# Two transformer layers with conv, compressed attention, gated linear attention and FFNs

A Trainium2 kernel in raw Bass, and a series of changes to it. Each change is traced through the code, then its result is given.

The kernel keeps one queue object per engine: `Line.do` appends an instruction with the semaphore counts it must wait for and returns its own count, and `emit` later writes the waits and increments. `bound` freezes the closure of every function given to `Line.do` when it is queued, so loop variables keep the value of their own pass. Weights stream as units through `RAW` slots into `HI` and `LO` parts, and `stationary` and `moving` form each product from three F32R matmuls. PSUM tiles are wrapped in `Bank`, whose `free` list names the readers that the next matmul into the bank must wait for. ScalarE and VectorE empty the banks, while the Pool queue, where each `do` is chained to the `do` before it, builds constants and issues small DMAs.

## The inputs

The reference program's inputs, by name, type and shape:

~~~text
x: float32 [1, 256, 1024]
w_in: float32 [1, 1024, 6192]
conv_w: float32 [1, 3, 512]
w_conv_out: float32 [1, 512, 1024]
cmp_pos_k: float32 [1, 32, 64]
cmp_w1_k: float32 [1, 2048, 256]
cmp_w2_k: float32 [1, 256, 64]
cmp_pos_v: float32 [1, 32, 64]
cmp_w1_v: float32 [1, 2048, 256]
cmp_w2_v: float32 [1, 256, 64]
w_attn_out: float32 [1, 1024, 1024]
w_o: float32 [1, 1024, 1024]
g_mix: float32 [1, 1024]
g_ffn: float32 [1, 1024]
w_gate: float32 [1, 1024, 2816]
w_up: float32 [1, 1024, 2816]
w_down: float32 [1, 2816, 1024]
g_final: float32 [1024]
attn_norm_g_2: float32 [1, 1024]
w_in_2: float32 [1, 1024, 2576]
q_norm_g_2: float32 [1, 64]
k_norm_g_2: float32 [1, 64]
lambda_vecs_2: float32 [1, 4, 64]
da_subln_g_2: float32 [1, 128]
rel_bias_2: float32 [32, 4]
gla_gate_w_2: float32 [1, 16, 128]
gla_gate_b_2: float32 [1, 128]
gla_norm_g_2: float32 [1, 64]
pool_w_2: float32 [1, 4, 64, 64]
pool_scale_2: float32 [1, 256]
w_out_2: float32 [1, 1024, 1024]
ffn_norm_g_2: float32 [1, 1024]
w_gate_2: float32 [1, 1024, 2816]
w_up_2: float32 [1, 1024, 2816]
w_down_2: float32 [1, 2816, 1024]
~~~

## The kernel

This version passes the check below. Parts that the changes do not touch are left out, as marked.

~~~python
import math
import types
import numpy as np
from contextlib import ExitStack
import concourse.bass as bass
from concourse import mybir
F32 = mybir.dt.float32
F32R = mybir.dt.float32r
BF16 = mybir.dt.bfloat16
ALU = mybir.AluOpType
ACT = mybir.ActivationFunctionType
AX = mybir.AxisListType
S = 256
DM = 1024
DFF = 2816
NH = 16
EPS = 1e-6
NEG = -1.0e30
SLOT = 2048
NRAW, NSPL, AHEAD = 4, 3, 2
NCH = 20
class Line:
    def __init__(self, sem, chained=False):
        self.sem, self.items, self.n, self.chained = sem, [], 0, chained
    def do(self, fn, *after):
        if self.chained and self.n:
            after = (*after, (self.sem, self.n))
        self.n += 1
        self.items.append((bound(fn), flat(after), self.sem, 1))
        return (self.sem, self.n)
    def dma(self, out, in_, mark, *after):
        mark[1] += 16
        self.items.append((lambda e: e.dma_start(out, in_), flat(after), mark[0], 16))
        return (mark[0], mark[1])
    def wait(self, *after):
        self.items.append((None, flat(after), None, 0))
    def emit(self, eng):
        seen = {}
        for fn, after, sem, by in self.items:
            for s, v in after:
                if seen.get(s.name, 0) < v:
                    eng.wait_ge(s, v)
                    seen[s.name] = v
            if fn is not None:
                fn(eng).then_inc(sem, by)
def bound(fn):
    cells = tuple(types.CellType(c.cell_contents) for c in fn.__closure__ or ())
    return types.FunctionType(fn.__code__, fn.__globals__, fn.__name__, fn.__defaults__, cells)
def flat(after):
    out = []
    for a in after:
        if isinstance(a, list):
            out += flat(a)
        elif a is not None:
            out.append(a)
    return out
class Bank:
    def __init__(self, t):
        self.t, self.free = t, []
    def __getitem__(self, k):
        return self.t[k]
class Unit:
    pass
def program(nc, A, out):
    ctx = ExitStack()
    with ctx:
        def sb(name, shape, dt=F32):
            return ctx.enter_context(nc.sbuf_tensor(name, shape, dt))
        def pb(name, shape, dt=F32):
            return Bank(ctx.enter_context(nc.psum_tensor(name, shape, dt)))
        def sem(name):
            return ctx.enter_context(nc.semaphore(name))
        X = sb("X", [128, 2, DM])
        TOK = sb("TOK", [128, 2, DM])
        GB = sb("GB", [128, 2, DM])
        AH = sb("AH", [128, NCH, S], F32R)
        AL = sb("AL", [128, NCH, S], F32R)
        RAW = [sb(f"RAW{i}", [128, SLOT]) for i in range(NRAW)]
        HI = [sb(f"HI{i}", [128, SLOT], F32R) for i in range(NSPL)]
        LO = [sb(f"LO{i}", [128, SLOT], F32R) for i in range(NSPL)]
        QT = sb("QT", [128, 2, 4, S])
        KT = sb("KT", [128, 2, 2, S])
        VV = sb("VV", [128, 2, 2, S])
        PR = sb("PR", [128, 4, S])
        PT = sb("PT", [128, 2, 512])
        SGC = sb("SGC", [128, 8, S])
        SGA = sb("SGA", [128, 8, S])
        UP = sb("UP", [128, 2, 272])
        CG = sb("CG", [128, 2, S])
        TMP = sb("TMP", [128, 2, 512])
        ident = sb("ident", [128, 128])
        identb = sb("identb", [128, 128], BF16)
        maskf = sb("maskf", [128, 256], BF16)
        maskc = sb("maskc", [128, 2, 32])
        gmask = sb("gmask", [128, 64])
        VT = sb("VT", [128, 48])
        VR = sb("VR", [48, 128])
        W2K = sb("W2K", [128, 2, 128])
        W2V = sb("W2V", [128, 2, 64])
        HT = sb("HT", [128, 2, 2, 60])
        KC = sb("KC", [128, 4, 32])
        GATE = sb("GATE", [128, 2, 3, 16])
        SM = sb("SM", [128, 8, 16])
        ST = sb("ST", [128, 32])
        CST = sb("CST", [128, 512])
        OH = sb("OH", [33, 384])
        RB = VV[0:33, :, :, :].rearrange("p a b c -> p (a b c)")[:, 0:512].rearrange("p (h n) -> p h n", h=4)
        REL = sb("REL", [32, 4])
        GS = sb("GS", [128, 320])
        LV = sb("LV", [128, 4, 64])
        GW = sb("GW", [16, 128])
        PW = sb("PW", [128, 2, 64])
        M = [pb(f"M{i}", [128, 512]) for i in range(3)]
        S2 = pb("S2", [128, 1024])
        T2 = [pb(f"T{i}", [128, 512]) for i in range(2)]
        OB = pb("OB", [128, 512])
        s_pe, s_act, s_dve, s_pool = sem("s_pe"), sem("s_act"), sem("s_dve"), sem("s_pool")
        pe, act, dve, pool, sp = Line(s_pe), Line(s_act), Line(s_dve), Line(s_pool, chained=True), Line(None)
        raw_mark = [[sem(f"s_raw{i}"), 0] for i in range(NRAW)]
        def mark(name):
            return [sem(name), 0]
        x_in = [sp.dma(X[:, t, :], A["x"][0, t * 128:(t + 1) * 128, :], mark(f"s_x{t}")) for t in range(2)]
        gb_mark = [mark("s_gb0"), mark("s_gb1")]
        def load_gain(i, src, *after):
            return pool.dma(GB[:, i, :], src.partition_broadcast(128), gb_mark[i], *after)
        g_mix = load_gain(0, A["g_mix"][0, :])
        def small(name, dst, src):
            return pool.dma(dst, src, mark("s_" + name))
        ident0 = pool.do(lambda e: e.memset(ident[:, :], 0.0))
        ident0b = pool.do(lambda e: e.memset(identb[:, :], 0.0))
        t_id = pool.do(lambda e: e.affine_select(out=ident[:, :], in_=ident[:, :], compare_op=ALU.not_equal, fill=1.0,
                                                 base=0, pattern=[[-1, 128]], channel_multiplier=1), ident0)
        t_idb = pool.do(lambda e: e.affine_select(out=identb[:, :], in_=identb[:, :], compare_op=ALU.not_equal,
                                                  fill=1.0, base=0, pattern=[[-1, 128]], channel_multiplier=1), ident0b)
        rows = [small("cw", VR[0:12, :], A["conv_w"][0].rearrange("k (c p) -> (k c) p", p=128)),
                small("pk", VR[12:28, :], A["cmp_pos_k"][0].rearrange("(l a) d -> l (a d)", a=2)),
                small("pv", VR[28:44, :], A["cmp_pos_v"][0].rearrange("(l a) d -> l (a d)", a=2)),
                small("ps", VR[44:46, :], A["pool_scale_2"][0, :].rearrange("(c p) -> c p", p=128)),
                small("gb", VR[46:47, :], A["gla_gate_b_2"])]
        mf0 = pool.do(lambda e: e.memset(maskf[:, :], 0.0))
        t_mf = pool.do(lambda e: e.affine_select(out=maskf[:, 128:256], in_=maskf[:, 128:256], compare_op=ALU.is_ge,
                                                 fill=NEG, base=0, pattern=[[-1, 128]], channel_multiplier=1), mf0)
        mc0 = pool.do(lambda e: e.memset(maskc[:, :, :], 0.0))
        t_mc = pool.do(lambda e: e.affine_select(out=maskc[:, :, :], in_=maskc[:, :, :], compare_op=ALU.is_ge,
                                                 fill=NEG, base=-31, pattern=[[128, 2], [-16, 32]],
                                                 channel_multiplier=1), mc0)
        kc0 = pool.do(lambda e: e.memset(KC[:, :, :], 0.0))
        VB = SGA[:, 4:8, :]
        cmp_used = []
        vc0 = pool.do(lambda e: e.memset(VB, 0.0))
        up0 = pool.do(lambda e: e.memset(UP[:, :, 0:2], 0.0))
        w2 = [small("w2a", W2K[:, :, 0:64], A["cmp_w2_k"][0].rearrange("(t p) n -> p t n", p=128)),
              small("w2b", W2K[:, :, 64:128], A["cmp_w2_k"][0].rearrange("(t p) n -> p t n", p=128)),
              small("w2c", W2V[:, :, :], A["cmp_w2_v"][0].rearrange("(t p) n -> p t n", p=128))]
        g_ffn = load_gain(1, A["g_ffn"][0, :])
        gm0 = pool.do(lambda e: e.memset(gmask[:, :], 1.0))
        t_gm = [pool.do(lambda e, h=h: e.affine_select(out=gmask[h * 64:h * 64 + 64, :], in_=gmask[h * 64:h * 64 + 64, :],
                                                       compare_op=ALU.is_ge, fill=0.0, base=0, pattern=[[1, 64]],
                                                       channel_multiplier=-1), gm0) for h in range(2)]
# ... lines 160 to 171 left out
        def cols(w, c0, n):
            units.append((w.rearrange("(t p) n -> p t n", p=128)[:, :, c0:c0 + n], w.shape[0] // 128, n))
        def wrows(w, k0):
            units.append((w.rearrange("(t p) n -> p t n", p=128)[:, k0:k0 + 2, :], 2, w.shape[1]))
        def ffn_units(g, u, d):
            for lo, hi in ((0, 6), (6, 11)):
                for i in range(lo, hi):
                    cols(g, 256 * i, 256)
                    cols(u, 256 * i, 256)
                for i in range(lo, hi):
                    wrows(d, 2 * i)
        w1 = A["w_in"][0]
        QO, KO, GBO = 1536, 2560, 4096
# ... lines 185 to 222 left out
        def load(i):
            src, nk, n = units[i]
            k = i % NRAW
            dst = RAW[k][:, 0:nk * n].rearrange("p (t n) -> p t n", t=nk)
            before = [made[i - NRAW].hi_done, made[i - NRAW].lo_done] if i >= NRAW else []
            if len(src.shape) == 4:
                for h in range(2):
                    t = sp.dma(dst[:, :, 128 * h:128 * h + 128], src[:, :, h, :], raw_mark[k], before)
            else:
                t = sp.dma(dst, src, raw_mark[k], before)
            loaded.append(t)
# ... lines 234 to 259 left out
        def unit():
            i = taken[0]
            taken[0] += 1
            while len(made) <= min(i + AHEAD, len(units) - 1):
                split(len(made))
            return made[i]
        def stationary(u, pick, dst, ch, after, kt0=0, first=True, last=True, acts=None, nk=None):
            nk = nk or u.nk
            def fn(e):
                for t in range(nk):
                    if acts is None:
                        ah, al = AH[:, ch + kt0 + t, :], AL[:, ch + kt0 + t, :]
                    else:
                        ah, al = acts(kt0 + t)
                    for n, (w, a) in enumerate(((u.hi, ah), (u.hi, al), (u.lo, ah))):
                        i = e.matmul(dst, pick(w[:, t, :]), a, start=(first and t == 0 and n == 0),
                                     stop=(last and t == nk - 1 and n == 2))
                return i
            u.used = pe.do(fn, u.ready, after)
            return u.used
        def moving(u, c0, n, dst, ch, tt, after, kt0=0, first=True, last=True):
            def fn(e):
                for t in range(u.nk):
                    ah = AH[:, ch + kt0 + t, tt * 128:tt * 128 + 128]
                    al = AL[:, ch + kt0 + t, tt * 128:tt * 128 + 128]
                    for k, (a, w) in enumerate(((ah, u.hi), (ah, u.lo), (al, u.hi))):
                        i = e.matmul(dst, a, w[:, t, c0:c0 + n], start=(first and t == 0 and k == 0),
                                     stop=(last and t == u.nk - 1 and k == 2))
                return i
            u.used = pe.do(fn, u.ready, after)
            return u.used
        def cut(c):
            return lambda w: w[:, 128 * c:128 * c + 128]
        turn = [0]
        def main():
            turn[0] += 1
            return M[turn[0] % 3]
        tturn = [0]
        def tbank():
            tturn[0] += 1
            return T2[tturn[0] % 2]
        def rstd(t, dep, tag, src):
            c = ST[:, t:t + 1]
            a = act.do(lambda e: e.activation(TOK[:, t, :], src, ACT.Square, accum_out=c), dep)
            b = dve.do(lambda e: e.tensor_scalar(ST[:, 2 + t:3 + t], c, 1.0 / DM, EPS, ALU.mult, ALU.add), a)
            d = act.do(lambda e: e.activation(ST[:, 4 + t:5 + t], ST[:, 2 + t:3 + t], ACT.Sqrt), b)
            return dve.do(lambda e: e.reciprocal(ST[:, 6 + t:7 + t], ST[:, 4 + t:5 + t]), d)
        def split_bank(b, c0, t, ready, before=None):
            v = b[:, :].rearrange("p (c q) -> p c q", c=4)
            hi = AH[:, c0:c0 + 4, t * 128:t * 128 + 128]
            lo = AL[:, c0:c0 + 4, t * 128:t * 128 + 128]
            h = act.do(lambda e: e.activation(hi, v, ACT.Copy), ready, before)
            l = dve.do(lambda e: e.tensor_tensor(lo, v, hi, ALU.subtract), ready, h, before)
            b.free = [h, l]
            return [h, l]
        def turn_tokens(src, c0, t, nb, dep, before=None):
            done = []
            for b in range(nb):
                bk = tbank()
                def fn(e, b=b, bk=bk):
                    for j in range(4):
                        k = 4 * b + j
                        i = e.transpose(bk[:, 128 * j:128 * j + 128], src[:, 128 * k:128 * k + 128], ident[:, :])
                    return i
                p = pe.do(fn, dep, t_id, bk.free)
                done += split_bank(bk, c0 + 4 * b, t, p, before)
            return done
        def norm_chunks(gi, gdep, dep, before=None):
            done, stt = [], []
            rs = [rstd(t, dep[t], "", X[:, t, :]) for t in range(2)]
            for t in range(2):
                n = dve.do(lambda e, t=t: e.scalar_tensor_tensor(TOK[:, t, :], X[:, t, :], ST[:, 6 + t:7 + t],
                                                                 GB[:, gi, :], ALU.mult, ALU.mult), rs[t], gdep)
                stt.append(n)
                done += turn_tokens(TOK[:, t, :], 0, t, 2, n, before)
            return done, stt
        def split_chunk(ch, src, dep, before=None):
            h = act.do(lambda e: e.activation(AH[:, ch, :], src, ACT.Copy), dep, before)
            l = dve.do(lambda e: e.tensor_tensor(AL[:, ch, :], src, AH[:, ch, :], ALU.subtract), dep, h, before)
            return [h, l]
# ... lines 340 to 413 left out
        for kv in range(2):
            hi, lo, dep = xs[kv]
            bs = [main(), main()]
            for half in range(2):
                u = unit()
                for hc in range(2):
                    def acts(k, hi=hi, lo=lo):
                        return hi[:, 60 * k:60 * k + 60], lo[:, 60 * k:60 * k + 60]
                    p = stationary(u, cut(hc), bs[hc][:, 0:60], 0, [dep, bs[hc].free if half == 0 else None],
                                   kt0=8 * half, first=(half == 0), last=(half == 1), acts=acts)
                    if half == 1:
                        a = act.do(lambda e, kv=kv, hc=hc, b=bs[hc]: e.activation(
                            HT[:, kv, hc, :], b[:, 0:60], ACT.Gelu_apprx_tanh), p)
                        bs[hc].free = [a]
                        t_h.append(a)
        b = main()
        def cmp_k(e):
            for hc in range(2):
                i = e.matmul(b[:, 0:60], W2K[:, hc, :], HT[:, 0, hc, :], start=(hc == 0), stop=(hc == 1))
            return i
        p = pe.do(cmp_k, t_h, w2, b.free)
        t_kc = act.do(lambda e, b=b: e.activation(KC[:, :, 0:15], b[:, 0:60].rearrange("p (h n) -> p h n", h=4),
                                                  ACT.Copy), p, kc0)
        b.free = [t_kc]
        b = main()
        def cmp_v(e, b=b):
            for g in range(4):
                for hc in range(2):
                    i = e.matmul(b[0:15, 64 * g:64 * g + 64], HT[:, 1, hc, 15 * g:15 * g + 15], W2V[:, hc, :],
                                 start=(hc == 0), stop=(hc == 1))
            return i
        p = pe.do(cmp_v, t_h, w2, b.free)
        t_vc = [act.do(lambda e, b=b, j=j: e.activation(VB[32 * j:32 * j + 15, :, 64 * j:64 * j + 64],
                                                        b[0:15, 0:256].rearrange("p (g d) -> p g d", g=4), ACT.Copy),
                       p, vc0) for j in range(4)]
        b.free = [t_vc[-1]]
        attn_end = []
        def coef(den, gate, n, dep, dst):
            a = dve.do(lambda e: e.tensor_scalar(dst, den, 1e-30, None, ALU.max), dep)
            b2 = dve.do(lambda e: e.reciprocal(dst, dst), a)
            return dve.do(lambda e: e.tensor_tensor(dst, dst, gate, ALU.mult), b2)
        def attention():
            t_pr, t_ptr, t_pt_free = [], [], []
            last_o = {}
            for t in range(2):
                sc = S2[:, :].rearrange("p (a c j n) -> p a c j n", a=2, c=4, j=4)
                def fn(e, t=t, sc=sc):
                    for h in range(16):
                        c, half, j = h // 8, (h // 4) % 2, h % 4
                        r = slice(64 * half, 64 * half + 64)
                        i = e.matmul(sc[:, half, c, j, :], QT[r, c, j, t * 128:t * 128 + 128], KC[r, 2 * c + half, :],
                                     start=True, stop=True)
                    return i
                p = pe.do(fn, t_q, t_kc, S2.free)
                pr = PR[:, 0:2, :].rearrange("p a (h n) -> p (a h) n", n=32)
                for half in range(2):
                    for c in range(2):
                        mk = maskc[:, t, :].unsqueeze(1).to_broadcast([128, 4, 32])
                        a = dve.do(lambda e: e.tensor_tensor(pr[:, 8 * c + 4 * half:8 * c + 4 * half + 4, :],
                                                             sc[:, half, c, :, :], mk, ALU.add), p, t_mc, t_ptr)
                S2.free = [a]
                nm = SM[:, 0, :]
                a = dve.do(lambda e: e.tensor_reduce(nm, pr, AX.X, ALU.max), a)
                a = dve.do(lambda e: e.tensor_scalar(nm, nm, -1.0e29, None, ALU.max), a)
                a = dve.do(lambda e: e.tensor_tensor(pr, pr, nm.unsqueeze(2).to_broadcast([128, 16, 32]),
                                                     ALU.subtract), a)
                flatp = PR[:, 0:2, :].rearrange("p a b -> p (a b)")
                ex = act.do(lambda e: e.activation(flatp, flatp, ACT.Exp), a)
                den = SM[:, 1, :]
                d = dve.do(lambda e: e.tensor_reduce(den, pr, AX.X, ALU.add), ex)
                cf = coef(den, GATE[:, t, 0, :], 16, [d, t_gate], SM[:, 2, :])
                yield
                bk = tbank()
                def fn2(e, bk=bk):
                    for g in range(4):
                        i = e.transpose(bk[:, 128 * g:128 * g + 128], flatp[:, 128 * g:128 * g + 128], ident[:, :])
                    return i
                p = pe.do(fn2, ex, t_id, bk.free)
                t_ptr = [p]
                a = act.do(lambda e, bk=bk: e.activation(PT[:, 0, :], bk[:, :], ACT.Copy), p, t_pt_free)
                bk.free = [a]
                yield
                for hb in range(2):
                    def fn3(e, hb=hb):
                        for g in range(2 * hb, 2 * hb + 2):
                            i = e.matmul(OB[:, 256 * (g % 2):256 * (g % 2) + 256], PT[:, 0, 128 * g:128 * g + 128],
                                         VB[:, g, :], start=True, stop=True)
                        return i
                    p = pe.do(fn3, a, t_vc, OB.free)
                    t_pt_free = [p]
                    cmp_used.append(p)
                    o = TOK[:, t, 512 * hb:512 * hb + 512].rearrange("p (h d) -> p h d", h=8)
                    ob = OB[:, :].rearrange("p (h d) -> p h d", h=8)
                    cb = SM[:, 2, 8 * hb:8 * hb + 8].unsqueeze(2).to_broadcast([128, 8, 64])
                    z = dve.do(lambda e, o=o, ob=ob, cb=cb: e.tensor_tensor(o, ob, cb, ALU.mult), p, cf)
                    OB.free = [z]
                    last_o[t, 2 * hb] = last_o[t, 2 * hb + 1] = z
                yield
            n_step = 0
            for br in range(2):
                for g in range(4):
                    c, half = g // 2, g % 2
                    r = slice(64 * half, 64 * half + 64)
                    for t in range(2):
                        w = 128 * (t + 1)
                        sc = S2[:, 0:4 * w].rearrange("p (j n) -> p j n", j=4)
                        def fn(e, t=t, sc=sc, w=w, r=r, c=c, br=br):
                            for b2 in range(t + 1):
                                nh = 4 // (t + 1)
                                m = maskf[:, 256 - w:256].unsqueeze(1).to_broadcast([128, nh, w])
                                e.matmul(S2[:, 512 * b2:512 * b2 + 512].rearrange("p (j n) -> p j n", j=nh),
                                         identb[:, :], m, start=True, stop=False)
                                for j in range(nh * b2, nh * b2 + nh):
                                    i = e.matmul(sc[:, j, :], QT[r, c, j, t * 128:t * 128 + 128], KT[r, br, c, 0:w],
                                                 start=False, stop=(j == nh * b2 + nh - 1))
                            return i
# ... lines 530 to 541 left out
                        for kb in range(t + 1):
                            bk = tbank()
                            def fn2(e, bk=bk, kb=kb):
                                for j in range(4):
                                    i = e.transpose(bk[:, 128 * j:128 * j + 128], PR[:, j, 128 * kb:128 * kb + 128],
                                                    ident[:, :])
                                return i
# ... lines 549 to 557 left out
                        def fn3(e, t=t, g=g, br=br):
                            for j in range(4):
                                for kb in range(t + 1):
                                    i = e.matmul(OB[:, 64 * j:64 * j + 64], PT[:, kb, 128 * j:128 * j + 128],
                                                 VV[:, br, kb, 64 * g:64 * g + 64], start=(kb == 0), stop=(kb == t))
                            return i
# ... lines 564 to 659 left out
        for i in range(4):
            u = unit()
            for c in range(2):
                ch = 2 * i + c
                b = main()
                p = stationary(u, cut(c), b[:, 0:S], 12, [ot, b.free])
                a = dve.do(lambda e, b=b, ch=ch: e.tensor_tensor(SGA[:, ch, :], b[:, 0:S], SGA[:, ch, :], ALU.mult),
                           p, mix_gate[ch])
                b.free = [a]
                a = dve.do(lambda e, ch=ch: e.tensor_tensor(SGA[:, ch, :], SGA[:, ch, :], SGC[:, ch, :], ALU.add),
                           a, conv_out[ch])
                mix += split_chunk(ch, SGA[:, ch, :], a, nt_used)
        ACCB = [(S2, 0), (S2, 512), (T2[0], 0), (T2[1], 0)]
        def acc(t, h):
            bank, o = ACCB[2 * t + h]
            return bank[:, o:o + 512]
        def down(ch0, n, dep, first, last, kt_of):
            for i in range(n):
                u = unit()
                for t in range(2):
                    for h in range(2):
                        p = moving(u, 512 * h, 512, acc(t, h), ch0, t,
                                   [dep, S2.free, T2[0].free, T2[1].free] if (first and i == 0) else dep,
                                   kt0=kt_of(i), first=(first and i == 0), last=(last and i == n - 1))
                        marks[t] = p
        def add_residual(dep):
            done = []
            for t in range(2):
                two = []
                for h in range(2):
                    two.append(dve.do(lambda e, t=t, h=h: e.tensor_tensor(
                        X[:, t, 512 * h:512 * h + 512], acc(t, h), X[:, t, 512 * h:512 * h + 512], ALU.add), marks[t]))
                done.append(two)
            S2.free, T2[0].free, T2[1].free = [done[0]], [done[1]], [done[1]]
            return done
        marks = {}
        down(0, 4, mix, True, True, lambda i: 2 * i)
        xr = add_residual(None)
        def ffn(gi, gdep, dep, scratch):
            nt2, stt = norm_chunks(gi, gdep, dep, [marks[0], marks[1]])
            gate_bank, up_bank = [M[0], M[1]], [M[2], OB]
            sl = [[], [], [], []]
            ff = {}
            slot_use = {}
            for n, (lo, hi) in enumerate(((0, 6), (6, 11))):
                for i in range(lo, hi):
                    u = unit()
                    ga = []
                    for c in range(2):
                        b = gate_bank[c]
                        p = stationary(u, cut(c), b[:, 0:S], 0, [nt2, b.free])
                        k = (2 * i + c) % 4
                        ga.append(act.do(lambda e: e.activation(scratch[:, k, :], b[:, 0:S], ACT.Silu), p, sl[k]))
                        b.free = [ga[c]]
                    u = unit()
                    for c in range(2):
                        b = up_bank[c]
                        p = stationary(u, cut(c), b[:, 0:S], 0, [nt2, b.free])
                        k = (2 * i + c) % 4
                        a = dve.do(lambda e: e.tensor_tensor(scratch[:, k, :], b[:, 0:S], scratch[:, k, :],
                                                             ALU.mult), p, ga[c])
                        b.free = [a]
                        f = 2 * i + c
                        sl[k] = split_chunk(8 + f % 12, scratch[:, k, :], a, slot_use.get(f - 12))
                        ff[f] = sl[k]
                for i in range(lo, hi):
                    down(8, 1, [ff[2 * i], ff[2 * i + 1]], n == 0 and i == 0, i == 10, lambda _, i=i: (2 * i) % 12)
                    slot_use[2 * i] = slot_use[2 * i + 1] = marks[1]
            return add_residual(None), stt
        xr, stt = ffn(1, g_ffn, xr, SGC)
        g_at2 = load_gain(1, A["attn_norm_g_2"][0, :], stt)
        xf = []
        for t in range(2):
            r1 = rstd(t, xr[t], "", X[:, t, :])
            xf.append(dve.do(lambda e, t=t: e.scalar_tensor_tensor(X[:, t, :], X[:, t, :], ST[:, 6 + t:7 + t],
                                                                   GB[:, 0, :], ALU.mult, ALU.mult), r1, g_fin))
        g_ffn2 = load_gain(0, A["ffn_norm_g_2"][0, :], xf)
        ROW = 384
        scratch = nc.dram_tensor("bias_rows", (4, 128, ROW), F32, kind="Internal").ap()
        rb0 = pool.do(lambda e: e.memset(RB[32:33, :, :], NEG), attn_end)
        t_rb = [dve.do(lambda e, h=h: e.tensor_copy(RB[0:32, h, :], REL[:, h:h + 1].to_broadcast([32, 128])), t_rel)
                for h in range(4)]
        BROW = TMP[:, :, :].rearrange("p a b -> p (a b)")
        bias_out, m_bias = [], mark("s_bias")
        BI = QT[:, :, :, :].rearrange("p a b c -> p (a b c)")[:, 0:1024].rearrange("p (h k) -> p h k", h=4)
        for h in range(4):
            b = main()
            p = pe.do(lambda e, h=h, b=b: e.matmul(b[:, 0:ROW], RB[:, h, :], OH[:, :], start=True, stop=True),
                      t_rb, rb0, t_oh, b.free)
            dst = BROW[:, 512 * (h % 2):512 * (h % 2) + ROW]
            a = act.do(lambda e, b=b, dst=dst: e.activation(dst, b[:, 0:ROW], ACT.Copy), p,
                       bias_out[h - 2:h - 1] if h >= 2 else None)
            b.free = [a]
            bias_out.append(pool.dma(scratch[h], dst, mark(f"s_bo{h}"), a))
        skew = bass.AP(scratch.tensor, 127, [[ROW - 1, 128], [128 * ROW, 4], [1, 256]])
        t_bi = pool.dma(BI, skew, m_bias, bias_out)
        nt, stt = norm_chunks(1, g_at2, xf, [marks[0], marks[1]])
        QK = SGC[:, :, :].rearrange("p a b -> p (a b)")[:, 0:2048].rearrange("p (t n) -> p t n", t=2)
# ... lines 758 to 767 left out
        SQ = PR[:, :, :].rearrange("p a b -> p (a b)")
        QKT = KT[:, :, :, :].rearrange("p a b c -> p (a b c)")
# ... lines 770 to 789 left out
                def fn(e, bk=bk, t=t, part=part):
                    for h in range(4):
                        o = 512 * part + 128 * h
                        i = e.transpose(bk[:, 128 * h:128 * h + 128], QK[:, t, o:o + 128], ident[:, :])
                    return i
# ... lines 795 to 809 left out
        def attention2():
            t_ptr, t_ptf = [], []
            for t in range(2):
                w = 128 * (t + 1)
                for h in range(4):
                    sc = S2[:, :].rearrange("p (m n) -> p m n", m=2)[:, :, 0:w]
                    def fn(e, t=t, h=h, w=w, sc=sc):
                        for m in range(2):
                            r = slice(64 * m, 64 * m + 64)
                            i = e.matmul(sc[:, m, :], QT2[r, h, t * 128:t * 128 + 128], KT2[r, h, 0:w],
                                         start=True, stop=True)
                        return i
# ... lines 822 to 839 left out
                    bk = tbank()
                    def fn2(e, bk=bk, t=t):
                        for kb in range(t + 1):
                            i = e.transpose(bk[:, 128 * kb:128 * kb + 128], PR[:, 0, 128 * kb:128 * kb + 128], ident[:, :])
                        return i
# ... lines 845 to 849 left out
                    def fn3(e, t=t, h=h):
                        for kb in range(t + 1):
                            i = e.matmul(OB[:, 128 * h:128 * h + 128], PT[:, 0, 128 * kb:128 * kb + 128],
                                         V2[:, kb, 128 * h:128 * h + 128], start=(kb == 0), stop=(kb == t))
                        return i
# ... lines 855 to 874 left out
        GQ = QT[:, 1, 0, :]
        GK = QT[:, 1, 1, :]
        GV = SGA[:, 4:6, :]
        GR = SGA[:, 6:8, :]
        LR = QT[:, 1, 2, :]
        PU = UP
# ... lines 881 to 951 left out
        MX = 8
# ... lines 953 to 955 left out
        b = main()
        p = pe.do(lambda e, b=b: e.matmul(b[:, 0:S], GW[:, :], LR[0:16, :], start=True, stop=True), t_gw, t_g["lr"], b.free)
        Z, E1, E2, LA, BB = (PR[:, 0, :], PR[:, 1, :], PR[:, 2, :], PR[:, 3, :], PT[:, 0, 0:256])
        a = dve.do(lambda e, b=b: e.tensor_scalar(Z, b[:, 0:S], VT[:, 46:47], None, ALU.add), p, att2)
        b.free = [a]
        zz = a
        a = act.do(lambda e: e.activation(E1, Z, ACT.Abs), zz)
        a = act.do(lambda e: e.activation(E1, E1, ACT.Exp, scale=-1.0), a)
        a = dve.do(lambda e: e.tensor_scalar(E1, E1, 1.0, None, ALU.add), a)
        ln = act.do(lambda e: e.activation(E2, E1, ACT.Ln), a)
        a = dve.do(lambda e: e.tensor_scalar(Z, Z, 0.0, None, ALU.min), zz)
        a = dve.do(lambda e: e.tensor_tensor(LA, Z, E2, ALU.subtract), a, ln)
        a = dve.do(lambda e: e.tensor_scalar(LA, LA, 1.0 / 16, None, ALU.mult), a)
        o1 = pool.do(lambda e: e.memset(QT[:, 1, 3, :], 1.0), att2)
        o2 = pool.do(lambda e: e.memset(QT[:, 1, 3, ::64], 0.0), o1)
        scan = dve.do(lambda e: e.tensor_tensor_scan(BB, QT[:, 1, 3, :], LA, 0.0, ALU.mult, ALU.add), a, o2)
        eb = act.do(lambda e: e.activation(E1, BB, ACT.Exp), scan)
        en = act.do(lambda e: e.activation(E2, BB, ACT.Exp, scale=-1.0), scan)
        KE = PT[:, 0, 256:512]
        ee = [act.do(lambda e, c=c: e.activation(KE[:, 64 * c:64 * c + 64], BB[:, 64 * c:64 * c + 64], ACT.Exp,
                                                 bias=BB[:, 64 * c + 63:64 * c + 64], scale=-1.0), scan)
              for c in range(4)]
        ke = dve.do(lambda e: e.tensor_tensor(KE, KE, GK, ALU.mult), ee, t_g["k"])
        qd = dve.do(lambda e: e.tensor_tensor(GQ, GQ, E1, ALU.mult), eb, t_g["q"])
        ki = dve.do(lambda e: e.tensor_tensor(GK, GK, E2, ALU.mult), en, ke)
        gb = [S2[:, 0:128], S2[:, 512:640], T2[0][:, 0:128], T2[1][:, 0:128]]
        def g_scores(e):
            for c in range(4):
                r = slice(64 * (c % 2), 64 * (c % 2) + 64)
                for h in range(4):
                    k = slice(32 * h, 32 * h + 32)
                    i = e.matmul(gb[h][r, 64 * (c // 2):64 * (c // 2) + 64], GK[k, 64 * c:64 * c + 64],
                                 GQ[k, 64 * c:64 * c + 64], start=True, stop=True,
                                 tile_position=(32 * h, 64 * (c % 2)))
            return i
        p = pe.do(g_scores, ki, qd, S2.free, T2[0].free, T2[1].free)
        AT = PT[:, 1, :].rearrange("p (h t q) -> p h t q", h=4, t=2)
        atm = [dve.do(lambda e: e.tensor_tensor(AT[:, h], gb[h].rearrange("p (t q) -> p t q", t=2),
                                                gmask[:, :].unsqueeze(1).to_broadcast([128, 2, 64]), ALU.mult), p, t_gm)
               for h in range(4)]
        S2.free = T2[0].free = T2[1].free = [atm[-1]]
        bk = tbank()
        def g_turn(e):
            for t in range(2):
                i = e.transpose(bk[:, 128 * t:128 * t + 128], KE[:, 128 * t:128 * t + 128], ident[:, :])
            return i
        p = pe.do(g_turn, ke, bk.free)
        KEN = CG[:, 0, :]
        t_ken = act.do(lambda e, bk=bk: e.activation(KEN, bk[:, 0:256], ACT.Copy), p)
        bk.free = [t_ken]
        STA = TMP[:, :, :].rearrange("p a (b n) -> p (a b) n", b=2)
        sta0 = pool.do(lambda e: e.memset(TMP[:, :, :], 0.0), att2)
        t_st = [sta0]
        for c in range(3):
            b = main()
            r = slice(64 * (c % 2), 64 * (c % 2) + 64)
            p = pe.do(lambda e: e.matmul(b[:, 0:256], KEN[r, 128 * (c // 2):128 * (c // 2) + 128],
                                         GV[r, c // 2, :], start=True, stop=True), t_ken, t_g["v"], b.free)
            for h in range(4):
                k, d = slice(32 * h, 32 * h + 32), slice(64 * h, 64 * h + 64)
                a = dve.do(lambda e: e.scalar_tensor_tensor(
                    STA[k, c + 1, d], STA[k, c, d], E1[k, 64 * c + 63:64 * c + 64], b[k, d], ALU.mult, ALU.add),
                    p, t_st[c], eb, sta0)
            b.free = [a]
            t_st.append(a)
        inter = main()
        def g_out(e):
            for c in range(4):
                r = slice(64 * (c % 2), 64 * (c % 2) + 64)
                for h in range(4):
                    o = 256 * (c // 2) + 64 * h
                    i = e.matmul(OB[r, o:o + 64], AT[r, h, c // 2, :], GV[r, c // 2, 64 * h:64 * h + 64],
                                 start=True, stop=True)
            return i
        def g_inter(e):
            for c in range(4):
                r = slice(64 * (c % 2), 64 * (c % 2) + 64)
                i = e.matmul(inter[r, 256 * (c // 2):256 * (c // 2) + 256], GQ[:, 64 * c:64 * c + 64], STA[:, c, :],
                             start=True, stop=True)
            return i
        p = pe.do(g_out, atm, t_g["v"], OB.free)
        p2 = pe.do(g_inter, t_st, qd, inter.free)
        GO = TOK[:, :, 512:768]
        g8 = GO.rearrange("p t (h d) -> p t h d", h=4)
        a = act.do(lambda e: e.activation(GO, OB[:, :].rearrange("p (t n) -> p t n", t=2), ACT.Copy), p)
        OB.free = [a]
        a = dve.do(lambda e: e.tensor_tensor(GO, inter[:, :].rearrange("p (t n) -> p t n", t=2), GO, ALU.add), a, p2)
        inter.free = [a]
        gq = PR[:, 0:2, :]
        a = dve.do(lambda e: e.tensor_tensor(gq, GO, GO, ALU.mult), a)
        sm = SM[:, 5, 0:8]
        a = dve.do(lambda e: e.tensor_reduce(sm, gq.rearrange("p t (h d) -> p (t h) d", h=4), AX.X, ALU.add), a)
        a = dve.do(lambda e: e.tensor_scalar(sm, sm, 1.0 / 64, EPS, ALU.mult, ALU.add), a)
        a = act.do(lambda e: e.activation(sm, sm, ACT.Sqrt), a)
        a = dve.do(lambda e: e.reciprocal(sm, sm), a)
        for t in range(2):
            a = dve.do(lambda e, t=t: e.tensor_tensor(g8[:, t], g8[:, t],
                                                      sm[:, 4 * t:4 * t + 4].unsqueeze(2).to_broadcast([128, 4, 64]),
                                                      ALU.mult), a)
        for t in range(2):
# ... lines 1056 to 1061 left out
        def g_back(e, bk=bk):
            for c in range(2):
                for t in range(2):
                    i = e.transpose(bk[:, 256 * c + 128 * t:256 * c + 128 * t + 128],
                                    TOK[:, t, 512 + 128 * c:512 + 128 * c + 128], ident[:, :])
            return i
# ... lines 1068 to 1073 left out
        PA = SGC[:, 0:3, :].rearrange("p a b -> p (a b)")[:, 0:544].rearrange("p (c n) -> p c n", c=2)
        PB = SGC[:, 4:7, :].rearrange("p a b -> p (a b)")[:, 0:544].rearrange("p (c n) -> p c n", c=2)
# ... lines 1076 to 1079 left out
        PC = SGC[:, 3, :]
        lo_, hi_ = slice(0, 64), slice(64, 128)
        cnt = CST[:, :].rearrange("p (c n) -> p c n", c=2)
        POOL = CG
# ... lines 1084 to 1093 left out
        def pool_mm(e, b=b):
            for c in range(2):
                for g in range(2):
                    r = slice(64 * g, 64 * g + 64)
                    i = e.matmul(b[r, 256 * c:256 * c + 256], PW[r, c, :], POOL[r, c, :], start=True, stop=True,
                                 tile_position=(64 * g, 64 * g))
            return i
# ... lines 1101 to 1110 left out
        fin = [sp.dma(out[0, t * 128:(t + 1) * 128, :], X[:, t, :], mark(f"s_out{t}"), xr[t]) for t in range(2)]
        sp.wait(fin)
        assert taken[0] == len(units) == len(made)
        block = ctx.enter_context(nc.Block())
        @block.sync
        def _(e):
            sp.emit(e)
        @block.scalar
        def _(e):
            act.emit(e)
        @block.vector
        def _(e):
            dve.emit(e)
        @block.tensor
        def _(e):
            pe.emit(e)
        @block.gpsimd
        def _(e):
            pool.emit(e)
            for m in bias_out:
                e.wait_ge(*m)
_INS = ['x', 'w_in', 'conv_w', 'w_conv_out', 'cmp_pos_k', 'cmp_w1_k', 'cmp_w2_k', 'cmp_pos_v', 'cmp_w1_v', 'cmp_w2_v',
# ... lines 1133 to 1152 left out
def kernel(**inputs):
    import concourse.bacc as bacc
    from concourse.bass_utils import run_bass_kernel_spmd as run
    nc = bacc.Bacc("TRN2", target_bir_lowering=False, num_devices=1)
    arrays = {n: np.ascontiguousarray(inputs[n]) for n in _INS}
    arrays.update(constants())
    aps = {n: nc.dram_tensor("in_" + n, a.shape, mybir.dt.from_np(a.dtype), kind="ExternalInput").ap()
           for n, a in arrays.items()}
    out = nc.dram_tensor("out_y", (1, S, DM), F32, kind="ExternalOutput").ap()
    program(nc, aps, out)
    r = run(nc, [{"in_" + n: a for n, a in arrays.items()}], core_ids=[0])
    return r.results[0]["out_y"]
~~~

## The check

Each version is built for the chip and then run in the instruction-level simulator with its race detector on. The run must end, and the outputs must be finite and agree with the reference within bounds. A version can fail by a data race (a PSUM bank conflict among them), a semaphore race, a deadlock, NaN or inf, wrong values, a read of memory that it has not written, or a refusal by the build. The simulator fills memory that was never written with NaN and refuses most reads of bytes that still belong to an earlier tile.

## Change 1, to the kernel above

~~~diff
--- before.py
+++ after.py
@@ -697,8 +697,8 @@
         xr = add_residual(None)
         def ffn(gi, gdep, dep, scratch):
             nt2, stt = norm_chunks(gi, gdep, dep, [marks[0], marks[1]])
-            gate_bank, up_bank = [M[0], M[1]], [M[2], OB]
-            sl = [[], [], [], []]
+            banks = [M[0], M[1], M[2], OB]
+            turn4, sl = 0, [[], [], [], []]
             ff = {}
             slot_use = {}
             for n, (lo, hi) in enumerate(((0, 6), (6, 11))):
@@ -706,19 +706,17 @@
                     u = unit()
                     ga = []
                     for c in range(2):
-                        b = gate_bank[c]
-                        p = stationary(u, cut(c), b[:, 0:S], 0, [nt2, b.free])
+                        p = stationary(u, cut(c), bs[c][:, 0:S], 0, [nt2, bs[c].free])
                         k = (2 * i + c) % 4
-                        ga.append(act.do(lambda e: e.activation(scratch[:, k, :], b[:, 0:S], ACT.Silu), p, sl[k]))
-                        b.free = [ga[c]]
+                        ga.append(act.do(lambda e, b=bs[c], k=k: e.activation(scratch[:, k, :], b[:, 0:S], ACT.Silu),
+                                         p, sl[k]))
                     u = unit()
                     for c in range(2):
-                        b = up_bank[c]
-                        p = stationary(u, cut(c), b[:, 0:S], 0, [nt2, b.free])
+                        p = stationary(u, cut(c), bs[c][:, 256:512], 0, [nt2])
                         k = (2 * i + c) % 4
-                        a = dve.do(lambda e: e.tensor_tensor(scratch[:, k, :], b[:, 0:S], scratch[:, k, :],
-                                                             ALU.mult), p, ga[c])
-                        b.free = [a]
+                        a = dve.do(lambda e, b=bs[c], k=k: e.tensor_tensor(scratch[:, k, :], b[:, 256:512],
+                                                                           scratch[:, k, :], ALU.mult), p, ga[c])
+                        bs[c].free = [a]
                         f = 2 * i + c
                         sl[k] = split_chunk(8 + f % 12, scratch[:, k, :], a, slot_use.get(f - 12))
                         ff[f] = sl[k]
~~~

The change makes each pair of gate and up products in `ffn` share a PSUM bank, gate in columns 0:256 and up in 256:512, taking banks from `bs`. Two things are to be checked: whether `bs` inside `ffn` names two banks whose earlier readers `bs[c].free` covers, and whether the up matmuls, waiting on `nt2` alone, are ordered safely against the Silu read of the same bank.

`ffn` assigns `banks` and `turn4` but never `bs`, so the name is looked up in `program`, where the loop over `kv` binds `bs = [main(), main()]`. `main()` steps through the three `M` banks, so two calls in a row give two different banks of 512 fp32 columns. The gate matmul waits for `bs[c].free`. The later `bs[c].free = [a]` names the multiply, which itself waits for `p` and `ga[c]`. Reuse by the next gate product is covered, although nothing rotates.

The up matmul writes `bs[c][:, 256:512]` after `u.ready` and `[nt2]` only. `nt2` comes from `norm_chunks`, ahead of the loop. With `AHEAD` at 2, `unit()` had the up unit split before the gate unit was taken, so both waits are older than the Silu `ga[c]`. PE can start the up product while ScalarE reads columns 0:256. The Trainium skill's page "PSUM — Partial Sum Buffer" says two engines on one bank and quadrant collide even at disjoint columns, so the first pass already races.

Verdict: it fails with a data race.

Result: the version failed with a data race.

~~~text
PsumBankConflict: PSUM bank conflict (core 0): PE WRITE(M1) and the earlier Activation READ(M1) both use PSUM bank 1, partitions 0-31, and nothing orders them: the earlier instruction is Activation instruction #204 and engine PE is only synchronized with Activation instructions through #202. Two engines may not access one 2048-byte PSUM bank within the same 32-partition quadrant at the same time, reads included and whether or not their bytes overlap (here partitions 0-127 on Activation and 0-127 on PE): the bank is one single-ported RAM per partition and the hardware does not arbitrate. On trn2 the NEFF runs to completion and NRT reports TRAINIUM_NC_ERROR_TYPE_PSUM_COLLISION (NRT_EXEC_COMPLETED_WITH_ERR, code 1004), a colliding read can return corrupted data and a colliding Activation or DVE write is mostly dropped; measured for every pairing of a PE write, an Activation read or write and a DVE read or write in one block, clean across quadrants and across banks. Order the two with a semaphore wait, or put them on different banks. (neuron-cc's scheduler fences such pairs, in a pass concourse does not run; Tile serializes the accesses to each PSUM bank.)
[cut]
~~~

## Change 2, to the kernel above

~~~diff
--- before.py
+++ after.py
@@ -697,28 +697,28 @@
         xr = add_residual(None)
         def ffn(gi, gdep, dep, scratch):
             nt2, stt = norm_chunks(gi, gdep, dep, [marks[0], marks[1]])
-            gate_bank, up_bank = [M[0], M[1]], [M[2], OB]
-            sl = [[], [], [], []]
+            banks = [M[0], M[1], M[2], OB]
+            turn4, sl = 0, [[], [], [], []]
             ff = {}
             slot_use = {}
             for n, (lo, hi) in enumerate(((0, 6), (6, 11))):
                 for i in range(lo, hi):
+                    bs = [banks[(turn4 + c) % 4] for c in range(2)]
+                    turn4 += 2
                     u = unit()
                     ga = []
                     for c in range(2):
-                        b = gate_bank[c]
-                        p = stationary(u, cut(c), b[:, 0:S], 0, [nt2, b.free])
+                        p = stationary(u, cut(c), bs[c][:, 0:S], 0, [nt2, bs[c].free])
                         k = (2 * i + c) % 4
-                        ga.append(act.do(lambda e: e.activation(scratch[:, k, :], b[:, 0:S], ACT.Silu), p, sl[k]))
-                        b.free = [ga[c]]
+                        ga.append(act.do(lambda e, b=bs[c], k=k: e.activation(scratch[:, k, :], b[:, 0:S], ACT.Silu),
+                                         p, sl[k]))
                     u = unit()
                     for c in range(2):
-                        b = up_bank[c]
-                        p = stationary(u, cut(c), b[:, 0:S], 0, [nt2, b.free])
+                        p = stationary(u, cut(c), bs[c][:, 256:512], 0, [nt2])
                         k = (2 * i + c) % 4
-                        a = dve.do(lambda e: e.tensor_tensor(scratch[:, k, :], b[:, 0:S], scratch[:, k, :],
-                                                             ALU.mult), p, ga[c])
-                        b.free = [a]
+                        a = dve.do(lambda e, b=bs[c], k=k: e.tensor_tensor(scratch[:, k, :], b[:, 256:512],
+                                                                           scratch[:, k, :], ALU.mult), p, ga[c])
+                        bs[c].free = [a]
                         f = 2 * i + c
                         sl[k] = split_chunk(8 + f % 12, scratch[:, k, :], a, slot_use.get(f - 12))
                         ff[f] = sl[k]
~~~

The change puts each gate and up product of `ffn` in the two halves of one bank and rotates pairs through `M[0]`, `M[1]`, `M[2]` and `OB`. Two things are to be checked: whether the up matmuls, waiting on `nt2` alone, are safe beside the Silu read of that bank, and whether `bs[c].free`, set only after the multiply, covers both readers before reuse.

The gate product fills `bs[c][:, 0:S]`, columns 0:256, and the up product fills columns 256:512. A bank holds 512 fp32 per partition, so both halves are one bank: `M[0]` for `c = 0` in the first pass. ScalarE reads the gate half in the Silu recorded as `ga[0]`. PE next has gate `c = 1`, waiting for a `bs[1].free` recorded before this pass, and then up `c = 0`, waiting for `u.ready` and `nt2`. `unit()` runs `AHEAD = 2` units in front, so the up unit was split before the gate unit was taken, and `nt2` too is older than the Silu. No PE wait names `ga[0]`. PE can write `M[0]` while ScalarE reads it, and disjoint columns do not protect a bank.

`bs[c].free = [a]` names the multiply, and the multiply waits for `p` and `ga[c]`. The next gate product in that bank, two passes on, therefore follows both readers. Reuse is ordered; the unordered pair is the Silu and the up matmul within one pass.

Verdict: it fails with a data race.

Result: the version failed with a data race.

~~~text
PsumBankConflict: PSUM bank conflict (core 0): PE WRITE(M0) and the earlier Activation READ(M0) both use PSUM bank 0, partitions 0-31, and nothing orders them: the earlier instruction is Activation instruction #204 and engine PE is only synchronized with Activation instructions through #202. Two engines may not access one 2048-byte PSUM bank within the same 32-partition quadrant at the same time, reads included and whether or not their bytes overlap (here partitions 0-127 on Activation and 0-127 on PE): the bank is one single-ported RAM per partition and the hardware does not arbitrate. On trn2 the NEFF runs to completion and NRT reports TRAINIUM_NC_ERROR_TYPE_PSUM_COLLISION (NRT_EXEC_COMPLETED_WITH_ERR, code 1004), a colliding read can return corrupted data and a colliding Activation or DVE write is mostly dropped; measured for every pairing of a PE write, an Activation read or write and a DVE read or write in one block, clean across quadrants and across banks. Order the two with a semaphore wait, or put them on different banks. (neuron-cc's scheduler fences such pairs, in a pass concourse does not run; Tile serializes the accesses to each PSUM bank.)
[cut]
~~~

## Change 3, to the kernel above

~~~diff
--- before.py
+++ after.py
@@ -456,21 +456,18 @@
             t_pr, t_ptr, t_pt_free = [], [], []
             last_o = {}
             for t in range(2):
-                sc = S2[:, :].rearrange("p (a c j n) -> p a c j n", a=2, c=4, j=4)
+                sc = S2[:, 0:512].rearrange("p (h n) -> p h n", h=16)
                 def fn(e, t=t, sc=sc):
                     for h in range(16):
                         c, half, j = h // 8, (h // 4) % 2, h % 4
                         r = slice(64 * half, 64 * half + 64)
-                        i = e.matmul(sc[:, half, c, j, :], QT[r, c, j, t * 128:t * 128 + 128], KC[r, 2 * c + half, :],
+                        i = e.matmul(sc[:, h, :], QT[r, c, j, t * 128:t * 128 + 128], KC[r, 2 * c + half, :],
                                      start=True, stop=True)
                     return i
                 p = pe.do(fn, t_q, t_kc, S2.free)
                 pr = PR[:, 0:2, :].rearrange("p a (h n) -> p (a h) n", n=32)
-                for half in range(2):
-                    for c in range(2):
-                        mk = maskc[:, t, :].unsqueeze(1).to_broadcast([128, 4, 32])
-                        a = dve.do(lambda e: e.tensor_tensor(pr[:, 8 * c + 4 * half:8 * c + 4 * half + 4, :],
-                                                             sc[:, half, c, :, :], mk, ALU.add), p, t_mc, t_ptr)
+                mk = maskc[:, t, :].unsqueeze(1).to_broadcast([128, 16, 32])
+                a = dve.do(lambda e, sc=sc, mk=mk: e.tensor_tensor(pr, sc, mk, ALU.add), p, t_mc, t_ptr)
                 S2.free = [a]
                 nm = SM[:, 0, :]
                 a = dve.do(lambda e: e.tensor_reduce(nm, pr, AX.X, ALU.max), a)
~~~

The change packs all sixteen compressed-score products of `attention` into `S2[:, 0:512]` in head order and adds `maskc` in one instruction instead of four. Two things are to be checked: whether matmuls reading partitions 0:64 and 64:128 of `QT` and `KC` may write that one bank without a wait between them, and whether `sc`, `mk` and `pr` agree on head order and shape.

`S2` is 1024 fp32 columns, two banks, and `S2[:, 0:512]` is one of them. In `fn`, heads 0 to 3 have `half` 0 and read `QT` and `KC` at partitions 0:64; heads 4 to 7 have `half` 1 and read 64:128. These are different row tiles of the PE array, and each product writes all 128 output partitions by 32 columns. The sixteen matmuls are one `pe.do`, so its waits precede the first, its increment follows the last, and none stands between heads 3 and 4. The version it starts from indexed `half` with a step of 512 columns, one bank per row tile. The Trainium skill's page "PSUM — Partial Sum Buffer" says different row tiles cannot write one bank and quadrant at the same time and that software must order them. Head 4 races head 3 in this bank.

The shapes agree: `sc`, `pr` and `mk` are all 128 by 16 by 32, and `8 * c + 4 * half + j` equals `h`. The mask add is correct, but the scores it reads come from colliding writes.

Verdict: it fails with a data race.

Result: the version failed with a data race.

~~~text
PsumBankConflict: PSUM bank conflict (core 0): PE WRITE(S2) and the earlier PE WRITE(S2) both use PSUM bank 3, partitions 0-31, and nothing orders them: the earlier instruction is PE instruction #751 and engine PE is only synchronized with PE instructions through #739. PSUM collision: two Tensor Engine matmuls from different row tiles (stationary operands at SBUF partitions 0 and 64, tiling mode 64x128) write the same PSUM bank quadrant (partitions 0-127 and 0-127) without ordering. The PE array runs different row tiles of one tiling mode concurrently; on trn2 this is NRT error 1004 (PSUM_COLLISION) at 4 or more fp32 columns per matmul and silently wrong sums at 1-2 columns. Order the two with a semaphore wait, or put them on different banks. (neuron-cc's scheduler fences such pairs, in a pass concourse does not run; Tile serializes the accesses to each PSUM bank.)
[cut]
~~~
